# A change to a kernel

A Trainium2 kernel in raw Bass. Each change is traced through the code before it is run; then its result is given, and at the end why.

## The inputs

From the reference program:

~~~python
D_MODEL = 1024
BATCH = 1
SEQ = 512
DEPTH = 2
CTX_LEN = 256
GRID_W = 64
HEAD_DIM = 64
ROPE_BASE = 10000.0
EPS = 1e-6
NEG_INF = -1e30
GDN_HEADS = D_MODEL // 128
GDN_DIM = 64
GDN_CHUNK = 64
SHORT_CONV = 3
DIFF_HEADS = D_MODEL // 256
DIFF_DIM = 64
DIFF_VDIM = 2 * DIFF_DIM
Q_BLOCK = 128
SWA_HEADS = D_MODEL // 128
SWA_KV_HEADS = 2
SWA_GROUP = SWA_HEADS // SWA_KV_HEADS
SWA_WINDOW = 128
SWA_BLOCK = 128
HY_CH = D_MODEL // 2
HY_ORDER = 2
HY_BANDS = 16
HY_EMB = 1 + 2 * HY_BANDS
HY_HID = 64
HY_MIN_DECAY = math.log(1e-2) / 1.5
HY_MAX_DECAY = math.log(1e-2) / 0.3
D_FF = ((8 * D_MODEL // 3 + 127) // 128) * 128
FFN_CONV = 3
N_MOD = 6
AB_SPLITS = (3 * GDN_HEADS * GDN_DIM, GDN_HEADS * GDN_DIM, 2 * GDN_HEADS, 2 * GDN_HEADS,
             DIFF_HEADS * 2 * DIFF_DIM, DIFF_HEADS * 2 * DIFF_DIM, DIFF_HEADS * DIFF_VDIM)
AB_OUT = GDN_HEADS * GDN_DIM + DIFF_HEADS * DIFF_VDIM
CD_OUT = SWA_HEADS * HEAD_DIM + HY_CH
~~~

The reference program's inputs, by name, type and shape:

~~~text
x: float32 [1, 512, 1024]
c: float32 [1, 1024]
ctx: float32 [1, 256, 1024]
c_ctx: float32 [1024]
w_mod: float32 [2, 1024, 6144]
b_mod: float32 [2, 6144]
norm_g: float32 [2, 4, 1024]
ffn_w_up: float32 [2, 1024, 5632]
ffn_conv: float32 [2, 3, 5632]
ffn_w_down: float32 [2, 2816, 1024]
ab_w_in: float32 [1, 1024, 3616]
ab_w_out: float32 [1, 1024, 1024]
gdn_conv: float32 [1, 3, 1536]
gdn_a_log: float32 [1, 2, 8]
gdn_dt_bias: float32 [1, 2, 8]
gdn_norm_g: float32 [1, 64]
diff_lambda: float32 [1, 4, 64]
diff_norm_g: float32 [1, 128]
cd_w_in: float32 [1, 1024, 2304]
cd_w_out: float32 [1, 1024, 1024]
swa_sink: float32 [1, 8]
hy_conv: float32 [1, 3, 1536]
hy_w1: float32 [1, 33, 64]
hy_b1: float32 [1, 64]
hy_w2: float32 [1, 64, 64]
hy_b2: float32 [1, 64]
hy_w3: float32 [1, 64, 2048]
hy_freq: float32 [1, 2, 64]
hy_bias: float32 [1, 2, 512]
~~~

## The kernel

This version passes the check below. Parts that the changes do not touch are left out, as marked.

~~~python
import math
from contextlib import ExitStack
import numpy as np
import concourse.bass as bass
from concourse import mybir
F32 = mybir.dt.float32
ALU = mybir.AluOpType
ACT = mybir.ActivationFunctionType
AX = mybir.AxisListType
D = 1024
KT = D // 128
N_X, N_Z = 512, 256
N_ALL = N_X + N_Z
TX, TZ = N_X // 128, N_Z // 128
TT = TX + TZ
D_FF = 2816
FT = D_FF // 128
# ... lines 18 to 28 left out
RING = 4
# ... lines 30 to 42 left out
    def put(name, a, rows=128):
# ... lines 44 to 102 left out
class Core:
# ... lines 104 to 106 left out
        self.mem = ctx.enter_context(nc.sbuf_tensor("mem", [128, 53200], F32))
        self.ps = ctx.enter_context(nc.psum_tensor("banks", [128, 8, 512], F32))
# ... lines 109 to 113 left out
        self.rows = self.mem[:, self.at - TT * D:self.at]
# ... lines 115 to 119 left out
        self.gates = self.room(4 * D).rearrange("p (v u d) -> p v u d", v=2, u=2)
        self.ht = self.room(KT * N_ALL)
        self.ring = self.room(RING * SLOT)
        self.small = self.room(12 * 96 + 16)
        self.arena = self.mem[:, self.at:53200]
# ... lines 125 to 134 left out
    def plan(self, name, views):
        self.range_of[name] = (len(self.loads), len(self.loads) + len(views))
        self.loads += views
# ... lines 138 to 140 left out
    def issue(self, sp, stage, freed, ahead=RING, earlier=None):
# ... lines 142 to 150 left out
    def stream(self, sp, stage, ahead=RING):
        hi = self.range_of[stage][1]
        for n in range(self.issued, min(hi + ahead, self.range_of["cd_out"][0] if hi < self.range_of["cd_out"][1] else len(self.loads))):
            if n - RING in self.used:
                sp.wait_ge(*self.used[n - RING])
            src = self.loads[n]
            sp.dma_start(self.slot(n, src.shape[1], src.shape[2]), src).then_inc(self.slot_in[n % RING], 16)
            self.issued = n + 1
# ... lines 159 to 199 left out
class Modulation:
    LOADS = 6 * 4
    def __init__(self, c, l):
        self.c, self.l = c, l
        o = c.arena_size - 3072
        self.mod, self.bias = c.arena[:, o:o + 1536], c.arena[:, o + 1536:o + 3072]
        self.gain = c.small[:, 0:512]
        self.weights = c.arena[:, o - 2048:o].rearrange("p (k n) -> p k n", k=2)
# ... lines 208 to 239 left out
    def drain(self, i, bank):
        c = self.c
        for g in range(4):
            p = slice(32 * g, 32 * g + 2)
            last = c.nc.vector.tensor_tensor(self.mod[p, 256 * i:256 * i + 256], c.ps[p, bank, 0:256],
                                             self.bias[p, 256 * i:256 * i + 256], ALU.add)
        return last
def ht_view(c):
    return c.ht.rearrange("p (k t) -> p k t", k=KT)
def token_tile(c, t):
    return c.x[:, t, :] if t < TX else c.z[:, t - TX, :]
def plan_all(c):
    a = c.a
    ktiles = lambda w: w.rearrange("(k p) n -> p k n", p=128)
    chunks = lambda w, n=256: [ktiles(w)[:, :, i:i + n] for i in range(0, w.shape[1], n)]
    down = lambda w: [ktiles(w)[:, h * 11:(h + 1) * 11, i:i + 128] for i in range(0, D, 128) for h in range(2)]
    by_pairs = lambda w, parts: [ktiles(w)[:, 11 * h + lo:11 * h + hi, i:i + 256]
                                 for i in range(0, D, 256) for lo, hi in parts for h in range(2)]
    def up(w):
        both = chunks(w, 128)
        return [both[i] for n in range(FT) for i in (n, FT + n)]
# ... lines 261 to 267 stand in the diff
    c.plan("ab_out", chunks(a["ab_w_out"][0]))
    c.plan("up0", up(a["ffn_w_up"][0]))
    c.plan("down0x", by_pairs(a["ffn_w_down"][0], FirstDownPairs.PARTS) * 2)
    c.plan("down0", down(a["ffn_w_down"][0]))
    c.plan("swa_q", chunks(cd[:, 0:512], 128))
    c.plan("hy_in", chunks(cd[:, 768:2304], 128))
    c.plan("swa_k", chunks(cd[:, 512:640], 128))
    c.plan("swa_v", chunks(cd[:, 640:768], 128))
    c.plan("cd_out", chunks(a["cd_w_out"][0]))
    c.plan("up1", up(a["ffn_w_up"][1]))
    c.plan("down1", by_pairs(a["ffn_w_down"][1], DownPairs.PARTS) * 2)
# ... lines 279 to 288 left out
def outc(c):
    return c.arena[:, 0:KT * N_ALL].rearrange("p (k t) -> p k t", k=KT)
def diff_buffers(c):
    o = KT * N_ALL
    qk = c.arena[:, o:o + 8 * N_ALL].rearrange("p (k t) -> p k t", k=8)
    v = c.arena[:, o + 8 * N_ALL:o + 8 * N_ALL + TT * 512].rearrange("p (t e) -> p t e", t=TT)
    return qk, v, o + 8 * N_ALL + TT * 512
def diff_attention(c):
    nc = c.nc
    st, sem = stage(c)
    qk, v, o = diff_buffers(c)
    out = outc(c)
    prob = c.arena[:, o:o + 6 * N_ALL].rearrange("p (b s m) -> p b s m", b=3, s=2)
    o += 6 * N_ALL
    turned = c.arena[:, o:o + 2 * N_ALL].rearrange("p (b m) -> p b m", b=2)
# ... lines 304 to 322 left out
    with st, nc.Block() as block:
# ... lines 324 to 389 left out
        def _(act):
# ... lines 391 to 398 left out
            def turned_copy(u):
# ... lines 400 to 403 left out
                nc.scalar.activation(turned[:, u % 2, N_X:N_ALL], turn[:, N_X:N_ALL], ACT.Copy).then_inc(turned_sb, 1)
# ... lines 405 to 484 left out
def gdn_projections(c):
    nc = c.nc
    st, sem = stage(c)
# ... lines 488 to 490 left out
    n_pairs, n_conv, n_norm = 8, 6, 4
# ... lines 492 to 498 left out
    with st, nc.Block() as block:
        names = ("strassen", "copied", "whole", "weights_joined", "tokens_joined", "drained", "convolved", "finished", "squared",
                 "summed", "kept", "logged", "rooted", "normed", "gate_done", "dve_chain", "gain_in")
        (strassen, copied, whole, weights_joined, tokens_joined, drained, convolved, finished, squared, summed, kept, logged,
# ... lines 503 to 513 left out
        def _(pe):
# ... lines 515 to 521 left out
            for i in range(n_pairs):
                w1, w2 = fast.weights(i, 0), fast.weights(i, 1)
                s1, s2, s4 = fast.sums(i)
                def times(name, weights, tokens):
                    q = 7 * i + fast.ORDER.index(name) - len(fast.bank_order)
                    if q >= 0:
# ... lines 528 to 530 left out
                        else:
                            pe.wait_ge(whole, 7 * of + fast.FREED[owner])
# ... lines 533 to 553 left out
        def _(act):
            f = nc.scalar.activation
            def middle(i, part):
                n = 2 * i + part
                act.wait_ge(whole, 7 * i + 6 + part)
                if i:
                    act.wait_ge(convolved, n - 1)
                f(qkv[:, n, :], raw(i, part), ACT.Identity, scale=gdn_tap(c, 1, n)).then_inc(drained, 1)
# ... lines 562 to 569 left out
            def open_gate(i):
                for part in range(2):
                    act.wait_ge(whole, 7 * i + 6 + part)
                    f(raw(i, part), raw(i, part), ACT.Silu).then_inc(gate_done, 1)
            for i in range(n_pairs):
# ... lines 575 to 580 left out
                f(raw(i, 0)[:, 0:fast.half], fast.out(i, "p1"), ACT.Copy).then_inc(copied, 1)
# ... lines 582 to 599 left out
        def _(dve):
            v = nc.vector
            link = chain(dve, dve_chain)
            def join_tokens():
                v.tensor_tensor(fast.t1, fast.b12, fast.b11, ALU.subtract).then_inc(tokens_joined, 1)
                dve.wait_ge(tokens_joined, 1)
                v.tensor_tensor(fast.t2, fast.b22, fast.t1, ALU.subtract).then_inc(tokens_joined, 1)
# ... lines 607 to 610 left out
            def join_weights(i):
                w1, w2 = fast.weights(i, 0), fast.weights(i, 1)
                s1, s2, s4 = fast.sums(i)
                for part in range(2):
                    c.arrived(dve, lo + 2 * i + part)
                v.tensor_tensor(s1, w2[:, 0:4], w2[:, 4:8], ALU.add).then_inc(weights_joined, 1)
                dve.wait_ge(weights_joined, 4 * i + 1)
                v.tensor_tensor(s2, s1, w1[:, 0:4], ALU.subtract).then_inc(weights_joined, 1)
                v.tensor_tensor(w2[:, 0:4], w1[:, 0:4], w2[:, 0:4], ALU.subtract).then_inc(weights_joined, 1)
                dve.wait_ge(weights_joined, 4 * i + 2)
                v.tensor_tensor(s4, w1[:, 4:8], s2, ALU.subtract).then_inc(weights_joined, 1)
# ... lines 622 to 624 left out
            def add_up(i, to, one, name):
                dve.wait_ge(strassen, 7 * i + fast.ORDER.index(name) + 1)
                v.tensor_tensor(to, one, fast.out(i, name), ALU.add).then_inc(whole, 1)
# ... lines 628 to 630 left out
            for i in range(n_pairs):
# ... lines 632 to 636 left out
                if 0 < i <= n_conv:
                    for n in (2 * (i - 1), 2 * (i - 1) + 1):
                        dve.wait_ge(drained, n + 1)
                        tile = raw(i - 1, n % 2)
                        convolve(c, link, qkv[:, n, :], tile, tile[:, N_X:N_ALL], N_Z, lambda t: gdn_tap(c, t, n)).then_inc(convolved, 1)
# ... lines 642 to 649 left out
                dve.wait_ge(whole, 7 * i + 1)
                add_up(i, second[0], first[1], "p7")
                dve.wait_ge(whole, 7 * i + 3)
# ... lines 653 to 656 left out
                dve.wait_ge(whole, 7 * i + 5)
# ... lines 658 to 672 left out
    st, sem = stage(c)
# ... lines 674 to 676 left out
    bank = lambda g, what: c.ps[:, 4 * (g % 2) + what, :]
# ... lines 678 to 738 left out
        self.kd, self.Y, self.S, self.T, self.X, self.D = (take(2) for _ in range(6))
# ... lines 740 to 744 left out
    st, sem = stage(c)
# ... lines 746 to 752 left out
    rows = lambda name, s: small(c, name)[:, 8 * s:8 * s + 8].unsqueeze(2).to_broadcast([128, 8, 64])
# ... lines 754 to 1134 left out
    st, sem = stage(c)
# ... lines 1136 to 1181 left out
def mix_and_up_programs(c, l, z, name, src, sem):
# ... lines 1183 to 1187 left out
    unit_banks, turn_banks = ((0, 1, 2, 3), ((4, 5), (6, 7))) if z else ((0, 2, 4, 6), ((1, 3), (5, 7)))
    out_lo, up_lo = c.range_of[name][0], c.range_of[f"up{l}"][0]
    ht = ht_view(c)
# ... lines 1191 to 1198 left out
    early, late = ((0, N_X), (N_X, N_ALL)) if z else ((0, 256), (256, N_X))
# ... lines 1200 to 1203 left out
    norm_rooted, scaled, turned, act_norm, dve_norm = (sem(n) for n in ("norm_rooted", "scaled", "turned",
                                                                      "act_norm", "dve_norm"))
    act_chain, up_product, drained, convolved, gated, done, dve_chain = \
        (sem(n) for n in ("act_chain", "up_product", "drained", "convolved", "gated", "done", "dve_chain"))
    strassen, copied, whole, weights_joined, tokens_joined, hidden_joined = \
        (sem(n) for n in ("strassen", "copied", "whole", "weights_joined", "tokens_joined", "hidden_joined"))
# ... lines 1210 to 1213 left out
    def tensor(pe):
# ... lines 1215 to 1224 left out
        def turn(i):
            pe.wait_ge(scaled, i + 1)
            if i >= 2:
                pe.wait_ge(act_norm, i - 1)
                pe.wait_ge(dve_norm, i - 1)
# ... lines 1230 to 1246 left out
        for i in range(last_pair):
            pe.wait_ge(act_norm, i + 1)
            pe.wait_ge(dve_norm, i + 1)
# ... lines 1250 to 1255 left out
        pe.wait_ge(act_norm, len(tiles))
        pe.wait_ge(dve_norm, len(tiles))
        for n in range(begun):
            for half in range(2):
                up(n, half, late).then_inc(up_product, 1)
        for n in range(begun, FT):
# ... lines 1262 to 1264 left out
            def times(name, weights, tokens):
                q = 7 * i + fast.ORDER.index(name)
                if q >= 8:
# ... lines 1268 to 1270 left out
                    else:
                        pe.wait_ge(whole, 7 * of + fast.FREED[owner])
# ... lines 1273 to 1292 left out
    def scalar(act):
        f = nc.scalar.activation
        square_link, link = chain(act, squared), chain(act, act_chain)
        def keep(n):
# ... lines 1297 to 1300 left out
            f(y[:, t % 4, 256 * j:256 * j + 256], c.ps[:, unit_banks[n % 4], 0:256], ACT.Copy).then_inc(act_out, 1)
# ... lines 1302 to 1312 left out
        def modulate(i):
# ... lines 1314 to 1318 left out
            last.then_inc(act_norm, 1)
# ... lines 1320 to 1335 left out
        def middle(n, half):
            act.wait_ge(whole, 7 * (n - begun) + 6 + half)
# ... lines 1338 to 1342 left out
            f(dst[:, 0:n_all], fast.raw(n, half), ACT.Identity, scale=middle_tap(n, half)).then_inc(drained, 1)
        for n in range(begun):
            for half in range(2):
# ... lines 1346 to 1350 left out
                f(dst[:, 0:N_X], c.ps[:, bank, :], ACT.Identity, scale=middle_tap(n, half)).then_inc(drained, 1)
                if z:
                    f(dst[:, N_X:n_all], c.ps[:, bank + 1, 0:z], ACT.Identity,
                      scale=middle_tap(n, half)).then_inc(drained, 1)
                if half == 0 and n:
                    gate(n - 1)
        for n in range(begun, FT):
# ... lines 1358 to 1361 left out
            f(fast.raw(n, 0)[:, 0:fast.half], fast.out(i, "p1"), ACT.Copy).then_inc(copied, 1)
# ... lines 1363 to 1366 left out
    def vector(dve, between):
# ... lines 1368 to 1392 left out
        def modulate(i):
# ... lines 1394 to 1399 left out
            last.then_inc(dve_norm, 1)
# ... lines 1401 to 1418 left out
        def join_tokens():
            dve.wait_ge(act_norm, len(tiles))
            dve.wait_ge(dve_norm, len(tiles))
            v.tensor_tensor(fast.t1, fast.b12, fast.b11, ALU.subtract).then_inc(tokens_joined, 1)
            dve.wait_ge(tokens_joined, 1)
            v.tensor_tensor(fast.t2, fast.b22, fast.t1, ALU.subtract).then_inc(tokens_joined, 1)
            dve.wait_ge(tokens_joined, 2)
            v.tensor_tensor(fast.t4, fast.b21, fast.t2, ALU.subtract).then_inc(tokens_joined, 1)
# ... lines 1427 to 1429 left out
        def join_weights(n):
            i = n - begun
            s1, s2, s4 = fast.sums(n)
            a11, a12 = fast.weights(n, 0)[:, 0:4, :], fast.weights(n, 0)[:, 4:8, :]
            a21, a22 = fast.weights(n, 1)[:, 0:4, :], fast.weights(n, 1)[:, 4:8, :]
            for half in range(2):
                c.arrived(dve, up_lo + 2 * n + half)
            v.tensor_tensor(s1, a21, a22, ALU.add).then_inc(weights_joined, 1)
            dve.wait_ge(weights_joined, 4 * i + 1)
            v.tensor_tensor(s2, s1, a11, ALU.subtract).then_inc(weights_joined, 1)
            v.tensor_tensor(a21, a11, a21, ALU.subtract).then_inc(weights_joined, 1)
            dve.wait_ge(weights_joined, 4 * i + 2)
            v.tensor_tensor(s4, a12, s2, ALU.subtract).then_inc(weights_joined, 1)
        def add_up(i, to, one, name):
            dve.wait_ge(strassen, 7 * i + fast.ORDER.index(name) + 1)
            v.tensor_tensor(to, one, fast.out(i, name), ALU.add).then_inc(whole, 1)
        def convolve_pair(n, half):
            dve.wait_ge(drained, per * 2 * begun + 2 * (n - begun) + half + 1)
# ... lines 1448 to 1463 left out
        for n in range(begun):
# ... lines 1465 to 1467 left out
            for half in range(2):
                dve.wait_ge(drained, per * (2 * n + half + 1))
# ... lines 1470 to 1474 left out
        for n in range(begun, FT):
# ... lines 1476 to 1486 left out
            dve.wait_ge(whole, 7 * i + 1)
            add_up(i, value_rows[0], gate_rows[1], "p7")
            dve.wait_ge(whole, 7 * i + 3)
            add_up(i, value_rows[1], value_rows[0], "p5")
            add_up(i, gate_rows[1], gate_rows[1], "p5")
            dve.wait_ge(whole, 7 * i + 5)
# ... lines 1493 to 1500 left out
    def gathered(pe):
        pe.wait_ge(whole, 7 * (FT - begun))
# ... lines 1503 to 1508 left out
    st, sem = stage(c)
# ... lines 1510 to 1523 left out
class FastPairs:
    ORDER = ("p1", "p2", "p6", "p5", "p7", "p3", "p4")
    FREED = {"p6": 1, "p2": 2, "p7": 3, "p5": 5, "p3": 6, "p4": 7}
    def __init__(self, c, lo, n_all, sums_of_tokens, bank_order, ht=None):
        self.c, self.lo, self.bank_order = c, lo, bank_order
        self.half = h = n_all // 2
        ht = ht_view(c) if ht is None else ht
# ... lines 1531 to 1542 left out
class PairFeatures(FastPairs):
    def __init__(self, c, sem, lo, n_pairs, n_rope, ht, n_all, token_sums, places, dst, raw, work, turn_banks, taps=None):
        FastPairs.__init__(self, c, lo, n_all, (token_sums[0], token_sums[1], token_sums[3]), places, ht)
        self.t3 = token_sums[2][:, 0:4 * self.half].rearrange("p (k t) -> p k t", k=4)
        self.n_pairs, self.n_rope, self.n_all, self.dst, self.raw, self.taps = n_pairs, n_rope, n_all, dst, raw, taps
        self.turn_banks = turn_banks
        self.turned_cos, self.turned_sin = (work[:, 1024 * i:1024 * i + 1024].rearrange("p (b t) -> p b t", b=2) for i in range(2))
        names = ("features_strassen", "features_copied", "features_whole", "features_weights", "features_tokens", "features_drained",
                 "features_convolved", "features_rotated", "features_done", "features_chain")
        (self.strassen, self.copied, self.whole, self.weights_joined, self.tokens_joined, self.drained, self.convolved,
         self.rotated, self.done, self.dve_chain) = (sem(n) for n in names)
        for n in range(2 * n_pairs):
            c.used[lo + n] = (self.strassen, 7 * (n // 2) + 7)
    def times(self, pe, i, name, weights, tokens):
        q = 7 * i + self.ORDER.index(name) - len(self.bank_order)
        if q >= 0:
# ... lines 1559 to 1561 left out
            else:
                pe.wait_ge(self.whole, 7 * of + self.FREED[owner])
# ... lines 1564 to 1566 left out
    def rotate(self, pe, n):
        pe.wait_ge(self.whole, 7 * (n // 2) + 6 + n % 2)
        behind = len(set(self.turn_banks))
        if n >= behind:
            pe.wait_ge(self.done, n - behind + 1)
        self.c.nc.tensor.matmul(self.c.ps[:, self.turn_banks[n % 2], :], self.c.tab["rot"], self.dst(n)[:, 0:N_X],
                                start=True, stop=True).then_inc(self.rotated, 1)
    def tensor(self, pe, between):
        for i in range(self.n_pairs):
            w1, w2 = self.weights(i, 0), self.weights(i, 1)
            s1, s2, s4 = self.sums(i)
            for part in range(2):
                self.c.arrived(pe, self.lo + 2 * i + part)
            self.times(pe, i, "p1", w1[:, 0:4], self.b11)
            if 0 < i <= self.n_rope:
                self.rotate(pe, 2 * i - 2)
            self.times(pe, i, "p2", w1[:, 4:8], self.b21)
            if 0 < i <= self.n_rope:
                self.rotate(pe, 2 * i - 1)
            pe.wait_ge(self.tokens_joined, 2)
            pe.wait_ge(self.weights_joined, 4 * i + 2)
            self.times(pe, i, "p6", s2, self.t2)
            between(pe, i, -1)
            self.times(pe, i, "p5", s1, self.t1)
            between(pe, i, 0)
            pe.wait_ge(self.tokens_joined, 4)
            pe.wait_ge(self.weights_joined, 4 * i + 4)
            self.times(pe, i, "p7", w2[:, 0:4], self.t3)
# ... lines 1595 to 1603 stand in the diff
        if n >= 2:
            act.wait_ge(self.convolved, n - 1)
        self.c.nc.scalar.activation(self.dst(2 * i + n % 2), self.raw(2 * i + n % 2), ACT.Identity,
                                    scale=self.taps(1, n)).then_inc(self.drained, 1)
    def scalar(self, act, between):
        for i in range(self.n_pairs + 1):
            if i > self.n_rope:
                for part in range(2):
                    self.middle(act, 2 * (i - 1 - self.n_rope) + part)
            if i < self.n_pairs:
                act.wait_ge(self.strassen, 7 * i + 1)
                self.c.nc.scalar.activation(self.raw(2 * i)[:, 0:self.half], self.out(i, "p1"), ACT.Copy).then_inc(self.copied, 1)
                between(act, i)
    def join_tokens(self, dve, n):
        v = self.c.nc.vector
        if n:
            dve.wait_ge(self.tokens_joined, n if n < 3 else 2)
        to, one, other = ((self.t1, self.b12, self.b11), (self.t2, self.b22, self.t1), (self.t3, self.b22, self.b12),
                          (self.t4, self.b21, self.t2))[n]
        v.tensor_tensor(to, one, other, ALU.subtract).then_inc(self.tokens_joined, 1)
    def join_weights(self, dve, i):
        v = self.c.nc.vector
        w1, w2 = self.weights(i, 0), self.weights(i, 1)
        s1, s2, s4 = self.sums(i)
        for part in range(2):
            self.c.arrived(dve, self.lo + 2 * i + part)
        v.tensor_tensor(s1, w2[:, 0:4], w2[:, 4:8], ALU.add).then_inc(self.weights_joined, 1)
        dve.wait_ge(self.weights_joined, 4 * i + 1)
        v.tensor_tensor(s2, s1, w1[:, 0:4], ALU.subtract).then_inc(self.weights_joined, 1)
        v.tensor_tensor(w2[:, 0:4], w1[:, 0:4], w2[:, 0:4], ALU.subtract).then_inc(self.weights_joined, 1)
        dve.wait_ge(self.weights_joined, 4 * i + 2)
        v.tensor_tensor(s4, w1[:, 4:8], s2, ALU.subtract).then_inc(self.weights_joined, 1)
    def add_up(self, dve, i, late):
        h = self.half
        (x11, x12), (x21, x22) = ([self.raw(2 * i + part)[:, at:at + h] for at in (0, h)] for part in range(2))
        def add(to, one, name):
            dve.wait_ge(self.strassen, 7 * i + self.ORDER.index(name) + 1)
            self.c.nc.vector.tensor_tensor(to, one, self.out(i, name), ALU.add).then_inc(self.whole, 1)
        if not late:
# ... lines 1643 to 1646 left out
        dve.wait_ge(self.whole, 7 * i + 1)
        add(x21, x12, "p7")
        dve.wait_ge(self.whole, 7 * i + 3)
        add(x22, x21, "p5")
        add(x12, x12, "p5")
        dve.wait_ge(self.whole, 7 * i + 5)
        add(x12, x12, "p3")
        add(x21, x21, "p4")
    def turn_rows(self, dve, link, n):
        c, v = self.c, self.c.nc.vector
        dve.wait_ge(self.whole, 7 * (n // 2) + 6 + n % 2)
# ... lines 1658 to 1662 left out
    def convolve_row(self, dve, link, n):
        i = self.n_rope + n // 2
        dve.wait_ge(self.drained, n + 1)
# ... lines 1666 to 1755 left out
class RowChain:
    def __init__(self, c, sem, n_chunks, ht=None, y=None):
        self.c, self.ht = c, ht
# ... lines 1759 to 1764 left out
        (self.squared, self.summed, self.rooted, self.inverted, self.gated, self.added, self.norm_squared, self.norm_rooted,
         self.norm_inverted, self.scaled, self.turned, self.act_norm, self.dve_norm) = (sem(n) for n in names)
# ... lines 1767 to 1798 left out
    def turn(self, pe, i, banks, depth=1):
        c = self.c
        pe.wait_ge(self.scaled, i + 1)
        if i >= depth:
            pe.wait_ge(self.act_norm, i - depth + 1)
            pe.wait_ge(self.dve_norm, i - depth + 1)
# ... lines 1805 to 1808 left out
    def modulate_act(self, act, i, banks):
# ... lines 1810 to 1815 left out
        last.then_inc(self.act_norm, 1)
    def modulate_dve(self, dve, i, banks):
# ... lines 1818 to 1824 left out
        last.then_inc(self.dve_norm, 1)
class Down:
    CHUNKS, BANKS = 8, 4
    def __init__(self, c, sem, rows, side, pairs):
        self.c, self.rows, self.side, self.pairs = c, rows, side, pairs
# ... lines 1830 to 1850 left out
    def keep_act(self, act, n):
        j, t = self.units[n]
        act.wait_ge(self.product, n + 1)
        self.c.nc.scalar.activation(self.rows.y[:, t, 128 * j:128 * j + 128], self.c.ps[:, n % self.BANKS, 0:128],
                                    ACT.Copy).then_inc(self.act_out, 1)
    def keep_dve(self, dve, n):
# ... lines 1857 to 1860 left out
        if n % 8 == 7:
            self.pairs.drain(dve, 4 + n // 8)
# ... lines 1863 to 1868 left out
class DownPairs:
    PARTS = ((0, 6), (6, 11))
    ORDER = ("p1", "p2", "p6", "p5", "p7", "p3", "p4")
    FREED = {"p6": 1, "p2": 2, "p7": 3, "p5": 5, "p3": 6, "p4": 7}
    STEPS, PER_GROUP, LOADS = 8, 4, "down1"
    def __init__(self, c, sem, rows):
        self.c, self.rows, self.n_parts = c, rows, len(self.PARTS)
        self.lo = c.range_of[self.LOADS][0]
        names = ("pairs_product", "pairs_copied", "pairs_whole", "pairs_joined")
        self.product, self.copied, self.whole, self.joined = (sem(n) for n in names)
# ... lines 1879 to 1923 left out
    def step(self, pe, s, complete=None):
        c, group = self.c, s // self.PER_GROUP
        for part in range(self.n_parts):
# ... lines 1927 to 1929 left out
            def times(name, rows, weights):
                if s and part == 0:
                    if name == "p1":
                        pe.wait_ge(self.copied, s)
                    else:
                        pe.wait_ge(self.whole, 7 * (s - 1) + self.FREED[name])
# ... lines 1936 to 1960 left out
    def keep_first(self, act, s):
        act.wait_ge(*self.done(s, "p1"))
        self.c.nc.scalar.activation(self.place(s, 0, 0), self.out("p1"), ACT.Copy).then_inc(self.copied, 1)
    def gather(self, dve, s):
        y11, y12, y21, y22 = (self.place(s, b, j) for b in range(2) for j in range(2))
        def add_up(to, one, name):
            dve.wait_ge(*self.done(s, name))
            self.c.nc.vector.tensor_tensor(to, one, self.out(name), ALU.add).then_inc(self.whole, 1)
# ... lines 1969 to 1971 left out
        dve.wait_ge(self.whole, 7 * s + 1)
        add_up(y21, y12, "p7")
        dve.wait_ge(self.whole, 7 * s + 3)
        add_up(y22, y21, "p5")
        add_up(y12, y12, "p5")
        dve.wait_ge(self.whole, 7 * s + 5)
        add_up(y12, y12, "p3")
        add_up(y21, y21, "p4")
    def square(self, act, s):
        for n, (b, j, ready) in enumerate(((0, 0, 2), (1, 1, 4), (0, 1, 6), (1, 0, 7)), 4 * s):
            t, chunk = 2 * (s // self.PER_GROUP) + b, 2 * (s % self.PER_GROUP) + j
            act.wait_ge(self.whole, 7 * s + ready)
# ... lines 1984 to 1987 left out
class FirstDownPairs(DownPairs):
    PARTS = ((0, 4), (4, 8), (8, 11))
    LOADS = "down0x"
    def __init__(self, c, sem, rows, side):
# ... lines 1992 to 1996 left out
        late, gate, spare = c.ht[:, 4 * D:6 * D], c.gates[:, 0].rearrange("p u d -> p (u d)"), c.arena[:, FT * N_ALL:]
        whole = lambda ap: [ap[:, 128 * lo:128 * hi] for lo, hi in self.PARTS]
# ... lines 1999 to 2016 left out
    def join_rows(self, dve, group, part):
# ... lines 2018 to 2021 left out
        if group and part == 0:
            dve.wait_ge(*self.done(self.PER_GROUP - 1, "p4"))
# ... lines 2024 to 2049 left out
    def drain(self, dve, part):
        if part == 0:
            dve.wait_ge(self.rows_in, self.side.ROWS_IN)
        dve.wait_ge(self.mod_used, 8 * (part + 1))
        self.side.drain(part, self.side_bank(part)).then_inc(self.mod_drained, 1)
class Features:
    def __init__(self, c, name, n_tiles, dst, kind, sem, banks, z=0, taps=None, cols=256, work=None, turn_banks=(6, 7)):
        self.c, self.name, self.n_tiles, self.dst, self.kind, self.z, self.taps = c, name, n_tiles, dst, kind, z, taps
        self.turn_banks = turn_banks
# ... lines 2059 to 2061 left out
        self.product, self.drained, self.done, self.rotated, self.dve_chain = (sem(f"{name}_{n}") for n in names)
# ... lines 2063 to 2069 left out
    def rotate(self, pe, n):
        c = self.c
        pe.wait_ge(self.drained, self.per_tile * n + 1)
        behind = len(set(self.turn_banks))
        if n >= behind:
            pe.wait_ge(self.done, n - behind + 1)
        c.nc.tensor.matmul(c.ps[:, self.turn_banks[n % 2], :], c.tab["rot"], self.raw[:, n % 2, :],
                           start=True, stop=True).then_inc(self.rotated, 1)
    def tensor(self, pe, ht, between=None):
        c, slots = self.c, len(self.banks)
        for n in range(self.n_tiles):
            if n >= slots:
                pe.wait_ge(self.drained, self.per_tile * (n - slots + 1))
                if self.kind == "conv":
                    pe.wait_ge(self.done, n - slots + 1)
            if n % self.per == 0:
                c.arrived(pe, self.lo + n // self.per)
            w = c.slot(self.lo + n // self.per, KT, self.cols)[:, :, n % self.per * 128:n % self.per * 128 + 128]
            for k in range(KT):
                last = c.nc.tensor.matmul(c.ps[:, self.bank(n)[0], :], w[:, k, :], ht[:, k, 0:N_X],
                                          start=k == 0, stop=k == KT - 1)
                if self.z:
                    last = c.nc.tensor.matmul(c.ps[:, self.bank(n)[1], 0:self.z], w[:, k, :], ht[:, k, N_X:N_X + self.z],
                                              start=k == 0, stop=k == KT - 1)
            last.then_inc(self.product, 1)
            if self.kind == "rope" and n:
                self.rotate(pe, n - 1)
            if between:
                between(pe, n)
        if self.kind == "rope":
            self.rotate(pe, self.n_tiles - 1)
    def scalar(self, act, between=None):
        c = self.c
        f = c.nc.scalar.activation
        for n in range(self.n_tiles):
# ... lines 2105 to 2112 left out
            else:
                f(self.dst[:, n, 0:N_X], px, ACT.Identity, scale=self.taps(1, n)).then_inc(self.drained, 1)
            if between:
                between(act, n)
    def vector(self, dve, between=None):
# ... lines 2118 to 2120 left out
        for n in range(self.n_tiles):
            dve.wait_ge(self.drained, self.per_tile * n + 1)
# ... lines 2123 to 2133 left out
def down_and_project(c):
    nc, a = c.nc, c.a
    st, sem = stage(c)
    ht = c.arena[:, 0:KT * N_ALL].rearrange("p (k t) -> p k t", k=KT)
    _, q, k_, _, v_, _, _, u, work = cd_buffers(c)
    rows = RowChain(c, sem, Down.CHUNKS, ht)
# ... lines 2140 to 2142 left out
    n_pairs, n_rope = 8, 2
# ... lines 2144 to 2147 left out
    fast = PairFeatures(c, sem, c.range_of["swa_q"][0], n_pairs, n_rope, ht, N_X, [c.ht[:, i * D:(i + 1) * D] for i in range(4)],
                        (4, 5, 0, 2), row, raw, work[:, 1024:3072], (6, 7),
                        lambda t, n: hy_tap(c, t, n))
    swa_k = Features(c, "swa_k", 1, k_, "rope", sem, [(1, 3)], z=N_Z, cols=128, work=work)
# ... lines 2152 to 2154 left out
    side_banks, turn_banks, late_banks = (2, 3, 4, 5), (4, 5), (1, 3)
    gate_banks = (1, 3, 6, 7)
    with st, nc.Block() as block:
        v_product, v_act, v_dve = sem("v_product"), sem("v_act"), sem("v_dve")
# ... lines 2159 to 2168 left out
        def _(pe):
# ... lines 2170 to 2173 left out
            pe.wait_ge(pairs.whole, 7 * pairs.STEPS)
# ... lines 2175 to 2181 left out
            def others(pe, i, late):
                if (i, late) == (0, -1):
                    pe.wait_ge(down.act_out, n_units // 2)
                if (i, late) == (0, 1):
                    pe.wait_ge(down.dve_out, n_units // 2)
                    rows.turn(pe, TX, late_banks)
                    pe.wait_ge(pairs.mod_drained, 6)
                if (i, late) == (1, 0):
                    rows.turn(pe, TX + 1, late_banks)
                if (i, late) == (3, 0):
                    pe.wait_ge(fast.done, 2 * n_rope)
                    pe.wait_ge(rows.act_norm, TT)
                    pe.wait_ge(rows.dve_norm, TT)
                    spread.turn_columns(1, gate_banks)
                if (i, late) in ((6, 0), (7, 0)):
                    pe.wait_ge(spread.gates_dve, 2)
                    pe.wait_ge(spread.gates_act, 2)
                    net.multiply(pe, i - 6)
                if (i, late) == (4, 1):
                    pe.wait_ge(spread.columns, 9)
                    spread.turn_gate(pe, 0, 0, 0, gate_banks)
                if (i, late) == (5, 1):
                    spread.turn_gate(pe, 1, 1, 0, gate_banks)
            pe.wait_ge(rows.act_norm, TX)
            pe.wait_ge(rows.dve_norm, TX)
# ... lines 2207 to 2210 left out
            pe.wait_ge(fast.copied, n_pairs)
            pe.wait_ge(fast.whole, 7 * n_pairs)
            w = c.slot(v_lo, KT, 128)
            for t in range(TT):
                bank = (0, 2, 4, 5)[t % 4]
                if t >= 4:
                    pe.wait_ge(v_dve if t % 2 else v_act, (t - 4) // 2 + 1)
# ... lines 2218 to 2222 left out
        def _(act):
# ... lines 2224 to 2247 left out
            def others(act, i):
                if i == 0:
                    rows.norm_root(act, TX + 1)
                    rows.modulate_act(act, TX, late_banks)
                if i == 1:
                    rows.modulate_act(act, TX + 1, late_banks)
                if i == 7:
                    net.sine(act, 0)
                if i in (4, 5):
                    act.wait_ge(rows.added, TT)
                    spread.keep_gate_act(act, i - 4, i - 4, 0, gate_banks)
# ... lines 2259 to 2261 left out
            for t in range(0, TT, 2):
                act.wait_ge(v_product, t + 1)
                nc.scalar.activation(v_[:, t, :], c.ps[:, (0, 2, 4, 5)[t % 4], 0:128], ACT.Copy).then_inc(v_act, 1)
        @block.vector
        def _(dve):
            dve.wait_ge(c.tables_back, 32)
            parts = pairs.n_parts
            for s in range(pairs.STEPS):
# ... lines 2270 to 2282 left out
                if s % 2:
                    pairs.drain(dve, s // 2)
            for q in range(n_units):
# ... lines 2286 to 2297 left out
                if q == 10:
                    dve.wait_ge(rows.act_norm, TX)
                    dve.wait_ge(rows.dve_norm, TX)
# ... lines 2301 to 2312 left out
            def others(dve, i):
                if i == 0:
                    rows.modulate_dve(dve, TX, late_banks)
                if i == 1:
                    rows.modulate_dve(dve, TX + 1, late_banks)
                if i == 2:
                    dve.wait_ge(pairs.mod_drained, 6)
                    spread.weight_gates(dve)
                if i == 3:
                    spread.keep_columns(dve, 1, gate_banks)
                if i in (4, 5):
                    dve.wait_ge(rows.added, TT)
                    spread.keep_gate_dve(dve, i - 4, i - 4, 0, gate_banks)
                if i in (6, 7):
                    net.reduce(dve, i - 6)
            fast.vector(dve, others)
            swa_k.vector(dve)
            for t in range(1, TT, 2):
                dve.wait_ge(v_product, t + 1)
                nc.vector.tensor_copy(v_[:, t, :], c.ps[:, (0, 2, 4, 5)[t % 4], 0:128]).then_inc(v_dve, 1)
def up_down_and_store(c):
    nc = c.nc
    st, sem = stage(c)
    rows = RowChain(c, sem, Down.CHUNKS)
# ... lines 2337 to 2383 left out
class GdnGates:
# ... lines 2385 to 2417 left out
        for bank, tokens in zip(banks, (slice(0, N_X), slice(N_X, N_ALL))):
# ... lines 2419 to 2424 left out
    def keep(self, act, banks):
# ... lines 2426 to 2428 left out
        f(self.groups[:, N_X:N_ALL], c.ps[:, banks[1], 0:N_Z], ACT.Copy).then_inc(self.kept, 1)
# ... lines 2430 to 2454 left out
        self.dve(eng, v.tensor_scalar(self.small("work"), alpha, -1.0, None, ALU.mult))
        self.dve(eng, v.tensor_tensor(self.small("work"), self.small("work"), alpha, ALU.min))
# ... lines 2457 to 2503 left out
        self.rows = c.small[:, 768:1024].rearrange("p (u d) -> p u d", u=4)
# ... lines 2505 to 2527 left out
def first_block(c):
    nc, a = c.nc, c.a
    st, sem = stage(c)
    ht = ht_view(c)
    out = outc(c).rearrange("p k t -> p (k t)")
    qk, v_, _ = diff_buffers(c)
    batch_rows = qk.rearrange("p k t -> p (k t)")[:, 0:512].rearrange("p (j c) -> p j c", j=4)
# ... lines 2535 to 2543 left out
    y = c.arena[:, KT * N_ALL + D:KT * N_ALL + D + TT * D].rearrange("p (t d) -> p t d", t=TT)
    rows = RowChain(c, sem, 1, ht, y)
# ... lines 2546 to 2549 left out
    gates = GdnGates(c, sem, out[:, 5632:6144], c.arena[:, 16384:16384 + N_ALL])
    lam = Lambda(c, sem)
    mod_lo, v_lo = c.range_of["mod0"][0], c.range_of["diff_v"][0]
    n_first = 8
    v_units = [(j, t) for j in range(2) for t in range(TT)]
    with st, nc.Block() as block:
# ... lines 2556 to 2558 left out
        mod_product, mod_drained, bias_in, gain_in = (sem(n) for n in ("mod_product", "mod_drained", "bias_in", "gain_in"))
        side_in = [sem("side_in_0"), sem("side_in_1")]
        v_product, v_act, v_dve = sem("v_product"), sem("v_act"), sem("v_dve")
        n_rows = sum(len(b) for b in batches[1:])
        first_rows_in = sem("first_rows_in")
        for n in range(n_first):
# ... lines 2565 to 2571 stand in the diff
        @block.sync
        def _(sp):
            def load_rows(j, came):
                r = 0
                for v in batches[j]:
                    sp.dma_start(batch_rows[r:r + v.shape[0], j, :], v).then_inc(came, 16)
                    r += v.shape[0]
            load_rows(0, first_rows_in)
            sp.dma_start(c.table[:, 0:128], a["t_table"][:, 0:128]).then_inc(ident_in, 16)
# ... lines 2581 to 2587 stand in the diff
        @block.gpsimd
        def _(pool):
            m.load_biases(pool, bias_in)
            gates.load(pool)
            m.load_gains(pool, gain_in)
# ... lines 2593 to 2601 left out
        def _(pe):
# ... lines 2603 to 2623 left out
                rows.turn(pe, t, (2 * (t % 4), 2 * (t % 4) + 1), 4)
            pe.wait_ge(rows.act_norm, TT)
            pe.wait_ge(rows.dve_norm, TT)
            def side(pe, q):
                if q % 4 == 0 and q >= n_first + 8:
# ... lines 2629 to 2635 stand in the diff
                if n == 1:
                    gates.pick(pe, 7)
                if n == 5:
# ... lines 2639 to 2649 stand in the diff
                    c.arrived(pe, v_lo + j)
                w = c.slot(v_lo + j, KT, 256)
                for k in range(KT):
                    last = nc.tensor.matmul(c.ps[:, bank, 0:256], ht[:, k, t * 128:(t + 1) * 128], w[:, k, :],
# ... lines 2654 to 2659 stand in the diff
                    pe.wait_ge(diff_qk.done, 8)
                    spread.turn_columns(1, (4, 5, 6, 7))
                if n == 7:
                    pe.wait_ge(spread.columns, 9)
                if n >= 8:
                    spread.turn_gate(pe, n - 8, (n - 8) // 2, n % 2, (4, 5, 6, 7))
        @block.scalar
        def _(act):
# ... lines 2668 to 2670 left out
            act.wait_ge(columns, 1)
            nc.scalar.activation(c.sc.rearrange("p k u -> p u k"),
                                 c.cols[:, 0, 64:80].rearrange("p (u k) -> p u k", u=2), ACT.Silu).then_inc(cond, 1)
            for t in range(TT):
                rows.norm_root(act, t, (x_in[t], 16))
# ... lines 2676 to 2694 stand in the diff
        def _(dve):
            v = nc.vector
            def keep_batch(j):
                n = sizes[j]
                dve.wait_ge(rows_turned, j + 1)
# ... lines 2700 to 2708 left out
            for i in range(2):
                dve.wait_ge(mod_product, 4 * i + 4)
                m.drain(i, 6 + i).then_inc(mod_drained, 1)
            spread.keep_columns(dve, 0, (4, 5, 6, 7))
            dve.wait_ge(spread.columns, 5)
            for t in range(TX, TT):
                rows.scale(dve, t)
            for t in range(TT):
                rows.modulate_dve(dve, t, (2 * (t % 4), 2 * (t % 4) + 1))
# ... lines 2718 to 2741 stand in the diff
                    drain(dve, 5)
                    dve.wait_ge(mod_drained, 6)
                    dve.wait_ge(gain_in, m.GAINS_IN)
                    spread.weight_gates(dve)
                if n == 6:
# ... lines 2747 to 2749 left out
def layer_ab(c):
# ... lines 2751 to 2756 left out
    mix_and_up(c, 0, N_Z, "ab_out", outc(c))
    down_and_project(c)
def cd_buffers(c):
    at = [KT * N_ALL]
    def take(n):
        at[0] += n
        return c.arena[:, at[0] - n:at[0]]
    out = c.arena[:, 0:KT * N_X].rearrange("p (k t) -> p k t", k=KT)
# ... lines 2765 to 2768 left out
    work = c.arena[:, at[0]:at[0] + 3072]
# ... lines 2770 to 2772 left out
    return out, q, k, k2, v, prob, turned, u, work
class Hyena:
    def __init__(self, c):
# ... lines 2776 to 2778 left out
        self.out = c.arena[:, 0:KT * N_X].rearrange("p (k t) -> p k t", k=KT)
        self.w3 = c.arena[0:HEAD, 4 * N_X:8 * N_X]
        self.fwd = four(c.arena[:, 4096:6144])
        self.kern = [four(c.ring[:, 4096 * i:4096 * i + 4096]) for i in range(2)]
        self.lags = four(c.ht[:, 0:4096])
# ... lines 2784 to 2787 left out
        spare = c.gates[:, :, 1, :].rearrange("p v (h n) -> p v h n", h=2)
# ... lines 2789 to 2794 left out
        self.v, self.x1, self.z1b = (tiles(c.ht[:, 2048 * i:2048 * i + 2048]) for i in range(3))
        u = 6144 + 3584
        self.spec = four(c.arena[:, u + 6144:u + 6144 + 4096])
# ... lines 2798 to 2807 left out
        self.c, self.hy, self.bank = c, hy, bank
# ... lines 2809 to 2845 left out
class Filters:
# ... lines 2847 to 2916 left out
    def keep_even(self, act, n):
        c, hy = self.c, self.hy
        if not self.is_lag(n):
            f, s = (n % 8 - 4) // 2, n % 2
            act.wait_ge(self.product, 2 * n + 1)
            c.nc.scalar.activation(hy.kern[n // 8][:, s, f], c.ps[:, self.banks[0], :], ACT.Copy).then_inc(self.even_kept, 1)
# ... lines 2923 to 2971 left out
def attention_and_filters(c):
    nc, a = c.nc, c.a
    st, sem = stage(c)
    out, q_, k_, k2, v_, prob, turned, _, _ = cd_buffers(c)
# ... lines 2976 to 2979 left out
    n_pairs = len(pairs)
# ... lines 2981 to 2988 left out
    with st, nc.Block() as block:
# ... lines 2990 to 3057 left out
        def _(act):
# ... lines 3059 to 3070 left out
            def turned_copy(u):
# ... lines 3072 to 3075 left out
                nc.scalar.activation(turned[:, u % 4, 0:n], turn[:, 0:n], ACT.Copy).then_inc(turned_sb, 1)
# ... lines 3077 to 3143 left out
def convolutions(c):
    nc, a = c.nc, c.a
    v = nc.vector
    st, sem = stage(c)
# ... lines 3148 to 3151 left out
    bank = lambda order, f: 4 * ((order + f) % 2)
# ... lines 3153 to 3155 left out
    with st, nc.Block() as block:
# ... lines 3157 to 3167 left out
        def _(pe):
# ... lines 3169 to 3172 left out
            def forward(order, f):
                for odd in range(2):
                    if f == 0:
                        if order:
                            pe.wait_ge(gated, 2 * odd + 2)
                        else:
                            pe.wait_ge(v_act, 2)
                            pe.wait_ge(v_dve, 2)
# ... lines 3181 to 3322 left out
~~~

## The check

Each version is built for the chip and then run in the instruction-level simulator with its race detector on. The run must end, and the outputs must be finite and agree with the reference within bounds. A version can fail by a data race, a semaphore race, a deadlock, NaN or inf, wrong values, a read of memory that it has not written, or a refusal by the build. The simulator fills memory that was never written with NaN and refuses most reads of bytes that still belong to an earlier tile.

## Change 1, to the kernel above

~~~diff
--- before.py
+++ after.py
@@ -261,7 +261,7 @@
     mods = lambda w: [ktiles(w)[:, k:k + 2, i * D:(i + 1) * D] for i in range(6) for k in range(0, KT, 2)]
     ab, cd = a["ab_w_in"][0], a["cd_w_in"][0]
     c.plan("mod0", mods(a["w_mod"][0])[0:8])
-    c.plan("diff_qk", chunks(ab[:, 2080:3104]))
+    c.plan("diff_qk", chunks(ab[:, 2080:3104], 128))
     c.plan("diff_v", chunks(ab[:, 3104:3616]))
     c.plan("gdn_qkv", chunks(ab[:, 0:1536], 128))
     c.plan("gdn_gate", chunks(ab[:, 1536:2048], 128))
@@ -1595,9 +1595,6 @@
             self.times(pe, i, "p3", s4, self.b22)
             self.times(pe, i, "p4", w2[:, 4:8], self.t4)
             between(pe, i, 1)
-        if self.n_rope == self.n_pairs:
-            for n in (2 * self.n_pairs - 2, 2 * self.n_pairs - 1):
-                self.rotate(pe, n)
     def middle(self, act, n):
         i = self.n_rope + n // 2
         act.wait_ge(self.whole, 7 * i + 6 + n % 2)
@@ -2565,7 +2562,12 @@
             c.used[mod_lo + n] = (mod_product, n + 1)
         for j in range(2):
             c.used[v_lo + j] = (v_product, TT * (j + 1))
-        diff_qk = Features(c, "diff_qk", 8, qk, "rope", sem, [(0, 1), (2, 3)], z=N_Z, work=out[:, 0:3072], turn_banks=(6, 6))
+        idle_gates = c.gates.rearrange("p v u d -> p (v u d)")
+        token_sums = [idle_gates[:, 0:1536], idle_gates[:, 1536:3072], c.arena[:, 13312:14848], c.arena[:, 14848:16384]]
+        qk_row = lambda n: qk[:, n, :]
+        diff_qk = PairFeatures(c, sem, c.range_of["diff_qk"][0], 4, 4, ht, N_ALL, token_sums, (0, 1, 2, 3), qk_row, qk_row,
+                               out[:, 0:2048], (6, 6))
+        v_banks = (1, 0, 2, 3)
         side_at = [1, 1, 2, 2, 2, 2, 2, 2]
         side_done = [n_first + sum(side_at[:n + 1]) for n in range(8)]
         side_bank = lambda q: 4 + q // 4 % 2
@@ -2581,7 +2583,7 @@
             c.prefetch(sp, "mod0")
             for j in range(1, len(batches)):
                 load_rows(j, rows_in)
-            c.stream(sp, "mod0", ahead=1)
+            c.stream(sp, "mod0", ahead=2)
             sp.dma_start(c.table[:, 128:TABLE_COLS], a["t_table"][:, 128:TABLE_COLS]).then_inc(table_in, 16)
             c.stream(sp, "diff_qk")
             c.stream(sp, "diff_v")
@@ -2629,7 +2631,10 @@
                     pe.wait_ge(mod_drained, q // 4 - 1)
                 pe.wait_ge(side_in[q % 2], 16 * ((q - n_first) // 2 + 1))
                 m.product(q, side_weights[q % 2], side_bank(q)).then_inc(mod_product, 1)
-            def others(pe, n):
+            def others(pe, i, late):
+                if late < 0:
+                    return
+                n = 2 * i + late
                 if n == 0:
                     pe.wait_ge(table_in, 16)
                     gates.multiply(pe, ht, (7, 5))
@@ -2639,11 +2644,11 @@
                     gates.sum(pe, 7)
                 for q in range(side_done[n] - side_at[n], side_done[n]):
                     side(pe, q)
-            diff_qk.tensor(pe, ht, others)
+            diff_qk.tensor(pe, others)
             for n, (j, t) in enumerate(v_units):
-                bank = n % 4
+                bank = v_banks[n % 4]
                 if n < 4:
-                    pe.wait_ge(diff_qk.drained, 16)
+                    pe.wait_ge(diff_qk.whole, 7 * 3 + FastPairs.FREED[("p7", "p5", "p3", "p4")[n]])
                 else:
                     pe.wait_ge(v_dve if n % 2 else v_act, (n - 4) // 2 + 1)
                 if t == 0:
@@ -2654,6 +2659,7 @@
                                             start=k == 0, stop=k == KT - 1)
                 last.then_inc(v_product, 1)
                 if n in (0, 2):
+                    diff_qk.rotate(pe, 6 + n // 2)
                     side(pe, m.LOADS - 2 + n // 2)
                 if n == 5:
                     pe.wait_ge(mod_drained, 6)
@@ -2676,19 +2682,19 @@
             act.wait_ge(spread.columns, 5)
             for t in range(TT):
                 rows.modulate_act(act, t, (2 * (t % 4), 2 * (t % 4) + 1))
-            def others(act, n):
-                if n == 0:
+            def others(act, i):
+                if i == 0:
                     gates.keep(act, (7, 5))
-                if n == 2:
+                if i == 1:
                     gates.soften(act)
                     lam.exp(act)
-                if n == 7:
+                if i == 3:
                     gates.exps(act)
             diff_qk.scalar(act, others)
             for n, (j, t) in enumerate(v_units):
                 if n % 2 == 0:
                     act.wait_ge(v_product, n + 1)
-                    nc.scalar.activation(v_[:, t, 256 * j:256 * j + 256], c.ps[:, n % 4, 0:256], ACT.Copy).then_inc(v_act, 1)
+                    nc.scalar.activation(v_[:, t, 256 * j:256 * j + 256], c.ps[:, v_banks[n % 4], 0:256], ACT.Copy).then_inc(v_act, 1)
                 if n >= 8:
                     spread.keep_gate_act(act, n - 8, (n - 8) // 2, n % 2, (4, 5, 6, 7))
         @block.vector
@@ -2718,24 +2724,30 @@
             def drain(dve, i):
                 dve.wait_ge(mod_product, 4 * i + 4)
                 m.drain(i, side_bank(4 * i)).then_inc(mod_drained, 1)
-            def others(dve, n):
-                if n == 1:
+            def others(dve, i):
+                if i == 0:
                     gates.spread(dve, 7)
                     lam.dot(dve)
-                if n == 3:
+                if i == 1:
                     gates.decay(dve)
                     lam.join(dve)
-                if n == 6:
+                if i == 2:
                     gates.tails(dve, 7)
-                for i in range(2, 5):
-                    if side_done[n] >= 4 * i + 4 > (side_done[n - 1] if n else 0):
-                        drain(dve, i)
+                if i:
+                    drain(dve, i + 1)
             dve.wait_ge(table_in, 16)
+            dve.wait_ge(rows.act_norm, TT)
+            dve.wait_ge(rows.dve_norm, TT)
+            for n in range(2):
+                diff_qk.join_tokens(dve, n)
+            diff_qk.join_weights(dve, 0)
+            for n in range(2, 4):
+                diff_qk.join_tokens(dve, n)
             diff_qk.vector(dve, others)
             for n, (j, t) in enumerate(v_units):
                 if n % 2:
                     dve.wait_ge(v_product, n + 1)
-                    v.tensor_copy(v_[:, t, 256 * j:256 * j + 256], c.ps[:, n % 4, 0:256]).then_inc(v_dve, 1)
+                    v.tensor_copy(v_[:, t, 256 * j:256 * j + 256], c.ps[:, v_banks[n % 4], 0:256]).then_inc(v_dve, 1)
                 if n == 1:
                     gates.weighted(dve)
                 if n == 3:
~~~

### Trace

1. The diff in order.
- Plan: `diff_qk` goes from four 256-column loads to eight 128-column loads.
- `PairFeatures.tensor`: the closing rotations for `n_rope == n_pairs` are removed.
- `first_block`: `Features` becomes `PairFeatures` with 4 pairs, product banks 0-3, turn bank 6, token sums in `c.gates` and in arena 13312-16384, work in `out[0:2048]`; `v_banks` is new.
- sync: `stream("mod0", ahead=2)`.
- PE: `others` takes `(i, late)`; the v units wait on `whole`; two `rotate` calls are added.
- ACT: gate work moves to pairs 0, 1, 3, and v copies read `v_banks`.
- DVE: gate work and drains move to pairs; norm waits, token joins and the first weight join are added.

2. Loads. `mod0` is loads 0-7, `diff_qk` 8-15, `diff_v` 16-17. `ahead=2` issues 8 and 9 after `used[4]` and `used[5]`, which are `mod_product` 5 and 6. Do those products need the table DMA behind them in the queue? The printed table wait, `pe.wait_ge(table_in, 16)`, sits in `others` at n=0, after the norm stage. The constructor sets `used[lo+n]` to `strassen` 7*(n//2)+7, so load 12 (slot 0) waits for 7 and load 16 for 21. PE's `p7` waits `weights_joined` 4i+4 before those counts, so DVE's in-place weight joins are finished before the slot is refilled. Four more loads leave every later load on the same `n % RING`. This closes.

3. Removed rotations. With 4 pairs, the loop issues `rotate(2i-2)` and `rotate(2i-1)` at i=1,2,3, hence 0-5. The v loop calls `rotate(6 + n // 2)` at n=0 and n=2, hence 6 and 7. The other printed user has 8 pairs and `n_rope` 2, and never took the removed branch. Rotation 6 waits `whole` 27 and `done` 6; rotation 7 waits `whole` 28 and `done` 7. Neither needs DVE to start a v drain, because units 0-3 wait only on `whole`. No rotation is lost.

4. Bank ownership at the hand-over. Products cycle through four places (the `- len(self.bank_order)` term shows that distance). Pair 3 numbers them 21-27: p1 bank 1, p2 bank 2, p6 bank 3, p5 bank 0, p7 bank 1, p3 bank 2, p4 bank 3. `v_banks = (1, 0, 2, 3)` pairs with `("p7", "p5", "p3", "p4")`. The waits are 24, 26, 27, 28, matching `FREED` values 3, 5, 6, 7. Unit 4 reuses bank 1 after `v_act` 1, which read unit 0; unit 5 reuses bank 0 after `v_dve` 1, which read unit 1. Both copies use `v_banks[n % 4]`. Each product is 384 fp32 columns, below the one-bank limit of 512. No early overwrite is found.

5. Side products. `side_done` is 9, 10, 12, 14, 16, 18, 20, 22. q=8 falls at (0,0), 11 at (1,0), 15 at (2,0), 16 at (2,1), 19 at (3,0), 20 at (3,1), and 22 and 23 in the v loop. DVE calls `drain(dve, i + 1)` at i=1,2,3, needing `mod_product` 12, 16, 20, all reachable by PE at (i,0). PE's q=16 waits `mod_drained` 3, supplied by DVE at pair 1. q=20 waits 4, supplied at pair 2. Drain 5 needs 24, issued after v unit 2. Side banks are 4 for q 8-11 and 16-19, 5 for 12-15 and 20-23. The chain moves forward.

6. Gate work. PE multiplies into banks 7 and 5 at (0,0), ACT keeps at pair 0, PE picks at (0,1), DVE spreads at pair 0. ACT softens at pair 1, DVE decays at pair 1, PE sums at n=5, that is (2,1). DVE tails follow at pair 2 and ACT exps at pair 3. Each consumer follows its producer with no dependency backwards. Bodies of these methods are left out. Could q=12 enter bank 5 at (1,1) before ACT has read it? The old order, multiply at n=0 then pick at n=1 and q=12 at n=3, is unchanged in PE terms; the wait inside `pick` is left out.

7. Token sums. 4*384 = 1536 floats fits each view. `y` spans 7168 to 13312, so t3 starts exactly at its end, and t4 ends at 16384, where the `GdnGates` buffer starts. The v tensor spans 12288 to 15360 and overlaps both. The last reads are PE's p7 and p4 of pair 3. The first v write waits `v_product` 1 on a later matmul, and the Trainium skill says matmuls start and complete in program order. That overlap closes. t1 and t2 lie in `c.gates[0:3072]`; gate copies start only at n >= 8, after PE's last p6 and p5. The location of `side_weights` is left out, so its disjointness cannot be shown here.

8. Token values. DVE waits for both norm counts at TT before reading `ht`. The first two joins raise `tokens_joined` to 2, the second self-waiting for 1; joins 2 and 3 wait 2. PE waits 2 before t2 and t1, and 4 before t3 and t4. `join_weights(0)` waits both arrivals and self-waits at 1 and 2, which covers read-after-write on DVE, for which the Trainium skill requires a semaphore. PE reads s2 and s1 after 2, and w2 and s4 after 4. Every new operand has a writer and a wait.

9. Raw and destination are the same qk row. ACT writes p1 there only after `strassen`, behind PE's norm waits, so the overlapping `y` has been consumed. `rotate` reads `dst(n)[:, 0:N_X]` after `whole` 7*(n//2)+6+n%2: 6 completes the first row with p3, 7 the second with p4. Context columns 512-767 are complete by the same adds. `rot` is loaded by PE's `table_in` wait at (0,0), before the first rotation.

10. Single turn bank. `(6, 6)` makes `behind` 1, so `rotate(1)`, placed between p2 and p6 of pair 1, waits `done` 1. Could DVE sit in the early adds of pair 1, waiting for p6 of that pair, before turning row 0? That order would lock PE and DVE together. The body of `PairFeatures.vector` is left out, so its order cannot be read. The printed user has two turn banks and would not expose it. The class does compute `len(set(self.turn_banks))`, so one bank is a case it provides for. This remains the main uncertainty.

11. End of the stage. `turn_columns` into banks 4-7 waits `mod_drained` 6 and `done` 8. DVE supplies `done` 8 after rotation 7 at unit 2, before its v drains. Unit 5 needs `v_dve` 1, which DVE reaches next. The ACT loop at i=4 skips `middle`, since 4 > 4 is false, so absent taps are not touched. No cycle appears in the printed tail.

12. Weighing. No certain fault follows from the printed lines. The riskiest new access is the v units writing banks 1, 0, 2, 3 behind pair 3, closed by `pe.wait_ge(diff_qk.whole, 7 * 3 + FastPairs.FREED[...])`. The remaining risks are a deadlock at `rotate(1)` if the unseen DVE order is unfavourable, then an unseen tenant of the token-sum regions. The forecast is a pass.

Verdict before the run: it passes the check (chance of passing: 71 in 100).

### Result

The version passed the check. It also gave the right result on a Trainium2 chip.

## Why change 1 passed

A near version failed with a data race:

~~~text
RaceCondition: Single-core race (core 0)
READ(mem) without proper synchronization with prior op WRITE(mem) which is Activation instruction #47, but this READ is only synchronized with Activation instructions through #46.
Prior Instruction I-952 : ACT Activation wait:S[features_strassen_1]>=8 out=[dt.float32@mem_set+38017:[[53200, 128], [1, 384]]] in=[dt.float32@banks_set+1536:[[4096, 128], [1, 384]], 0, 1, 0] func=ActivationFunctionType.Copy  update:S[features_copied_1]++1
[cut]
~~~

From that version to this one:

~~~diff
--- before.py
+++ after.py
@@ -2563,5 +2563,6 @@
         for j in range(2):
             c.used[v_lo + j] = (v_product, TT * (j + 1))
-        token_sums = [y[:, 0:6, :].rearrange("p t d -> p (t d)")[:, 1536 * i:1536 * i + 1536] for i in range(4)]
+        idle_gates = c.gates.rearrange("p v u d -> p (v u d)")
+        token_sums = [idle_gates[:, 0:1536], idle_gates[:, 1536:3072], c.arena[:, 13312:14848], c.arena[:, 14848:16384]]
         qk_row = lambda n: qk[:, n, :]
         diff_qk = PairFeatures(c, sem, c.range_of["diff_qk"][0], 4, 4, ht, N_ALL, token_sums, (0, 1, 2, 3), qk_row, qk_row,
~~~

The easiest place to break was where the four token sums live. `qk_row = lambda n: qk[:, n, :]` makes the qk rows both raw space and destination, over arena floats 6144 to 12288, and the sums are read again by every pair's products. The near version cut them from `y`, arena 7168 to 13312, giving t1 7168 to 8704.

The message's write waits `features_strassen` at 8 = 7*1+1 and reads psum offset 1536, bank 3, where p1 of pair 1 falls. It is ACT's copy of that product into row 2, whose first 384 floats are arena 7680 to 8064, inside t1. The reader is not named; likely it is PE's `self.times(pe, i, "p5", s1, self.t1)` in pair 1. No printed wait on `copied` precedes that read. A wait would not save the value either, since t1 must survive until the last pair.

The line that holds is `token_sums = [idle_gates[:, 0:1536], idle_gates[:, 1536:3072], c.arena[:, 13312:14848], c.arena[:, 14848:16384]]`: no part meets a qk row. The v tensor, 12288 to 15360, does overlap t3 and t4, but its first copy follows a v matmul issued after pair 3, and the TensorE page has matmuls complete in program order. The deciding rule comes from the code: storage reused by every pair must not be a destination written before the last pair reads it.

The trace in hindsight. The forecast was right. Step 7 decided it by placing t1 and t2 in `c.gates` and t3 and t4 from 13312, past `y`. It tested them against `y`, the v tensor and gate copies, but never against the qk rows, the near version's fault; step 9 set those rows only against `y`. Step 12 named the v banks as the riskiest access instead. 

Step 10 rested on the left-out `PairFeatures.vector`, step 6 on the body of `pick`, and step 7 on the unseen place of `side_weights`. The result settles the doubt about a deadlock at `rotate(1)`, and shows no race in this run over bank 5 or `side_weights`.

To carry over. When a projection is changed to share precomputed sums across all its pairs, lay the sums' address ranges against every destination row written before the last pair reads them, as well as against the buffers they replace.
